# A change to a kernel

A Trainium2 kernel in raw Bass. Each change is traced through the code before it is run; then its result is given, and at the end why.

## The inputs

From the reference program:

~~~python
D_MODEL = 1024
BATCH = 1
SEQ = 256
DEPTH = 1
HGRN_HEADS = 4
HGRN_DK = 128
HGRN_DV = 128
HGRN_WIDTH = HGRN_HEADS * HGRN_DK
HGRN_CHUNK = 64
ATT_HEADS = 8
ATT_DH = 64
ATT_WIDTH = ATT_HEADS * ATT_DH
IDX_HEADS = 8
IDX_DH = 64
TOPK_MAX = 256
Q_BLOCK = 128
REL_BUCKETS = 32
REL_MAX_DIST = 128
N_EXPERTS = 32
TOP_K = 4
D_FF = 1024
SWIGLU_ALPHA = 1.702
SWIGLU_LIMIT = 7.0
MOE_BLOCK = 256
NORM_EPS = 1e-6
N_MOD = 6
IN_WIDTHS = (
    HGRN_WIDTH, HGRN_WIDTH, HGRN_HEADS * HGRN_DV, HGRN_HEADS * HGRN_DV,
    ATT_WIDTH, ATT_DH, ATT_DH,
    IDX_HEADS * IDX_DH, IDX_DH, IDX_HEADS,
    D_MODEL, D_MODEL,
)
IN_COLS = sum(IN_WIDTHS)
kernel_name = "hybrid_hgrn2_dsa_moe_adaln"
_drawn_inputs = setup_inputs
def setup_inputs(seed: int = 0) -> dict:
    key = jax.random.key(seed)
    ks = jax.random.split(key, 20)
    def nrm(k, shape, fan_in, scale=1.0):
        return jax.random.normal(k, shape, jnp.float32) * (scale * fan_in ** -0.5)
    def gain(k, shape):
        return 1.0 + 0.02 * jax.random.normal(k, shape, jnp.float32)
    return {
        "x": jax.random.normal(ks[0], (BATCH, SEQ, D_MODEL), jnp.float32),
        "c": jax.random.normal(ks[1], (BATCH, D_MODEL), jnp.float32),
        "w_ada": nrm(ks[2], (DEPTH, D_MODEL, N_MOD * D_MODEL), D_MODEL, 0.5),
        "b_ada": 0.02 * jax.random.normal(ks[3], (DEPTH, N_MOD * D_MODEL), jnp.float32),
        "norm_mix_w": gain(ks[4], (DEPTH, D_MODEL)),
        "w_in": nrm(ks[5], (DEPTH, D_MODEL, IN_COLS), D_MODEL),
        "hgrn_lb_logits": 0.5 * jax.random.normal(ks[6], (DEPTH, HGRN_WIDTH), jnp.float32),
        "hgrn_norm_w": gain(ks[7], (DEPTH, HGRN_HEADS * HGRN_DV)),
        "rel_bias": 0.5 * jax.random.normal(ks[8], (REL_BUCKETS, ATT_HEADS), jnp.float32),
        "w_proj_a": nrm(ks[9], (DEPTH, HGRN_HEADS * HGRN_DV, D_MODEL), HGRN_HEADS * HGRN_DV),
        "w_proj_b": nrm(ks[10], (DEPTH, ATT_WIDTH, D_MODEL), ATT_WIDTH),
        "w_out": nrm(ks[11], (DEPTH, D_MODEL, D_MODEL), D_MODEL),
        "norm_ffn_w": gain(ks[12], (DEPTH, D_MODEL)),
        "w_router": nrm(ks[13], (DEPTH, D_MODEL, N_EXPERTS), D_MODEL),
        "b_router": 0.01 * jax.random.normal(ks[14], (DEPTH, N_EXPERTS), jnp.float32),
        "w_mlp1": nrm(ks[15], (DEPTH, N_EXPERTS, D_MODEL, 2 * D_FF), D_MODEL),
        "b_mlp1": 0.02 * jax.random.normal(ks[16], (DEPTH, N_EXPERTS, 2 * D_FF), jnp.float32),
        "w_mlp2": nrm(ks[17], (DEPTH, N_EXPERTS, D_FF, D_MODEL), D_FF),
        "b_mlp2": 0.02 * jax.random.normal(ks[18], (DEPTH, N_EXPERTS, D_MODEL), jnp.float32),
        "final_norm_w": gain(ks[19], (D_MODEL,)),
    }
def setup_inputs(seed=0):
    import zlib
    import numpy as np
    out = dict(_drawn_inputs(seed))
    spreads = {}
    factors = {'norm_mix_w': 5.454,
     'hgrn_norm_w': 8.0,
     'norm_ffn_w': 13.903,
     'b_router': 34.135,
     'b_mlp1': 25.035,
     'b_mlp2': 64.0,
     'final_norm_w': 7.822,
     'rel_bias': 4.315}
    for name, (base, spread) in spreads.items():
        noise = np.random.default_rng([zlib.crc32(name.encode()), seed]).standard_normal(out[name].shape)
        drawn = base * np.exp(spread * noise) if base else spread * noise
        out[name] = __import__('jax').numpy.asarray(drawn.astype(out[name].dtype))
    for name, factor in factors.items():
        out[name] = (out[name] * factor).astype(out[name].dtype)
    return out
~~~

## The kernel

This version passes the check below. Parts that the changes do not touch are left out, as marked.

~~~python
import math
from contextlib import ExitStack
import concourse.bass as bass
from concourse import mybir
P = 128
F32 = mybir.dt.float32
F32R = mybir.dt.float32r
BF16 = mybir.dt.bfloat16
I32 = mybir.dt.int32
U8 = mybir.dt.uint8
ALU = mybir.AluOpType
ACT = mybir.ActivationFunctionType
AX_X = mybir.AxisListType.X
EPS = 1e-6
HGRN_H, HGRN_D = 4, 128
ATT_H, ATT_D = 8, 64
# ... lines 17 to 20 left out
SLOTS = 64
# ... lines 22 to 28 left out
HALVES = (64, 32, 16, 8, 4, 2, 1)
# ... lines 30 to 39 left out
Z_IQ, Z_IK, Z_KV, Z_QB, Z_F, Z_Q, Z_V, Z_G, Z_GATE = 0, 2, 3, 4, 6, 8, 10, 12, 14
# ... lines 41 to 49 left out
def build(nc, x, c, w_ada, b_ada, norm_mix_w, w_in, hgrn_lb_logits, hgrn_norm_w, rel_bias, w_proj_a,
          w_proj_b, w_out, norm_ffn_w, w_router, b_router, w_mlp1, b_mlp1, w_mlp2, b_mlp2,
          final_norm_w, k_ident, k_fold, k_bucket, k_masks, k_iota, k_upper, k_more, k_items, out):
    T, D = x.shape[1], x.shape[2]
    TT, KC = T // P, D // P
# ... lines 55 to 63 left out
    with ctx:
        def sem(name):
            return ctx.enter_context(nc.semaphore(name))
        def sb(name, shape, dt, stack=ctx):
            return stack.enter_context(nc.sbuf_tensor(name, shape, dt))
# ... lines 69 to 71 left out
        x_sb = sb("x_sb", [P, TT, D], F32)
        h = sb("h", [P, TT, D], F32)
        hT = sb("hT", [P, KC, T], F32)
        mod = sb("mod", [P, 3, D], F32)
        gate_f = sb("gate_f", [P, D], F32)
        norm_w = sb("norm_w", [P, D], F32)
# ... lines 78 to 80 left out
        small = sb("small", [P, 64], F32)
        lists = sb("lists", [1, 128], F32)
        lists_i = sb("lists_i", [1, 128], I32)
        mix = ExitStack()
        with mix:
            bias = sb("bias", [P, 3, ATT_H, P], F32, mix)
            relu = sb("relu", [P, 2, 512], F32, mix)
            score = sb("score", [P, TT, T], F32, mix)
            pT = sb("pT", [P, 3, ATT_H, P], F32, mix)
            decay = sb("decay", [P, HGRN_H, T], F32, mix)
            level_e = sb("level_e", [P, HGRN_H, T], F32, mix)
            level_x = sb("level_x", [P, 2, HGRN_H, T], F32, mix)
            aT = sb("aT", [P, 2, HGRN_H, P], F32, mix)
            aT_off = sb("aT_off", [P, HGRN_H, P], F32, mix)
            z = sb("z", [P, len(Z_BLOCKS), 512], F32, mix)
            acc = sb("acc", [P, 2, D], F32, mix)
            masks = sb("masks", [P, 8, P], U8, mix)
            upper = sb("upper", [P, 2, P], F32, mix)
            onw = sb("onw", [P, 512], F32, mix)
            lb = sb("lb", [P, 4, HGRN_H], F32, mix)
            wr = sb("wr", [P, KC, NE], F32, mix)
# ... lines 102 to 107 stand in the diff
        moe = ctx
        w_hi = sb("w_hi", [P, PARTS, 1024], F32R, moe)
        w_lo = sb("w_lo", [P, PARTS, 1024], F32R, moe)
# ... lines 111 to 113 left out
        h_parts = sb("h_parts", [P, TT, 3, D], BF16, moe)
        b1T = sb("b1T", [P, NE * 16], F32, moe)
        st = sb("st", [P, T], F32, moe)
# ... lines 117 to 120 left out
        sig = sb("sig", [P, 4, SLOTS], F32, moe)
# ... lines 122 to 124 left out
        yacc = hT[:, :, :].rearrange("p k t -> p (k t)").rearrange("p (a n) -> p a n", a=TT)
        ps = ctx.enter_context(nc.psum_tensor("ps", [P, 8, 512], F32))
# ... lines 127 to 130 left out
        ld_ffn = sem("ld_ffn")
# ... lines 132 to 142 left out
        sq_done = sem("sq_done")
        ln_in = sem("ln_in")
        ln_out = sem("ln_out")
        h_ready = sem("h_ready")
# ... lines 147 to 149 left out
        z_ready = sem("z_ready")
# ... lines 151 to 169 left out
        hg_exp = sem("hg_exp")
        hg_lin = sem("hg_lin")
        lvl_d = sem("lvl_d")
        lvl_e = sem("lvl_e")
        lvl_x = sem("lvl_x")
        lvl_mm = sem("lvl_mm")
        lvl_at = sem("lvl_at")
# ... lines 177 to 188 left out
        h2_ready = sem("h2_ready")
        h2_mm = sem("h2_mm")
        h2T_ready = sem("h2T_ready")
        rt_mm = sem("rt_mm")
# ... lines 193 to 200 left out
        list_mm = sem("list_mm")
        list_ready = sem("list_ready")
# ... lines 203 to 205 left out
        y_start = sem("y_start")
        parts_ready = sem("parts_ready")
# ... lines 208 to 232 left out
        fin_ready = sem("fin_ready")
# ... lines 234 to 256 left out
        w2_v = w_mlp2[0].rearrange("e (k p) n -> p e k n", p=P)
        W1_COL = [0, FF, 512, FF + 512]
        def split_count(u):
# ... lines 260 to 265 stand in the diff
            def slot_read(kind, i):
                if kind == "ada":
                    sp.wait_ge(ada_used, i + 1)
# ... lines 269 to 274 left out
            for n, (kind, i) in enumerate(stream):
# ... lines 276 to 310 left out
            sp.wait_ge(list_ready, 1)
# ... lines 312 to 316 left out
            for tt in range(TT):
                sp.wait_ge(fin_ready, tt + 1)
# ... lines 319 to 321 left out
        def _(pool):
# ... lines 323 to 336 left out
            for n in range(3):
                pool.dma_start(BADA_DST[n], bada_rows[n:n + 1, :].broadcast_to([P, D])).then_inc(ld_bada[n], 16)
            assert len(small_loads) + 3 == N_SMALL
            pool.wait_ge(brow_ready, 1)
            pool.dma_start(bias_dram, brow.rearrange("h (o j) -> h o j", o=1).broadcast_to([ATT_H, P, 384])).then_inc(brow_out, 16)
# ... lines 342 to 346 left out
            pool.wait_ge(h_ready, 2)
            for n in range(3, 6):
                pool.dma_start(BADA_DST[n], bada_rows[n:n + 1, :].broadcast_to([P, D])).then_inc(ld_bada[n], 16)
            pool.dma_start(norm_w[:, :], norm_ffn_w[0:1, :].broadcast_to([P, D])).then_inc(ld_ffn, 16)
            for tt in range(TT):
                S = (tt + 1) * P
                pool.wait_ge(score_sum, tt + 1)
                nc.gpsimd.affine_select(out=score[:, tt, 0:S], in_=score[:, tt, 0:S], compare_op=ALU.is_ge,
                                        fill=DEAD, base=tt * P, pattern=[[-1, S]],
                                        channel_multiplier=1).then_inc(score_causal, 1)
            for tt in range(TT):
                S = (tt + 1) * P
                pool.wait_ge(picked, tt + 1)
                nc.gpsimd.affine_select(out=score[:, tt, 0:S], in_=score[:, tt, 0:S], compare_op=ALU.is_ge,
                                        fill=DEAD, base=tt * P, pattern=[[-1, S]],
# ... lines 362 to 364 left out
                           b_mlp1[0].rearrange("e (c n) -> (e c) n", n=P)
                           .rearrange("(m p) n -> p m n", p=P)).then_inc(ld_b, 16)
# ... lines 367 to 372 stand in the diff
            def body(g):
                e = pool.value_load(lists_i[0:1, bass.ds(g + ITEM_E, 1)], min_val=0, max_val=NE - 1)
                pool.wait_ge(pick_ready, g * 2 + 2)
                pool.wait_ge(st_mm, g + 1)
                for tt in range(TT):
                    gate = route[:, tt, 4, bass.ds(e, 1)].broadcast_to([P, SLOTS])
                    for k in range(2):
                        nc.gpsimd.tensor_tensor(pick_g[:, tt, k * SLOTS:(k + 1) * SLOTS], pick[:, tt, :], gate,
                                                ALU.mult).then_inc(doubled, 1)
# ... lines 382 to 387 left out
        def _(a):
            a.dma_start(cc[:, 0, :], c[0].rearrange("(p j) -> p j", j=KC)).then_inc(ld_first, 16)
            a.dma_start(ident[:, :], k_ident).then_inc(ld_first, 16)
            a.dma_start(x_sb[:, :, :], x[0].rearrange("(t p) d -> p t d", p=P)).then_inc(ld_x, 16)
            a.dma_start(lb[:, 0, :], hgrn_lb_logits[0].rearrange("(h d) -> d h", d=P), allow_slow_non_contiguous=True).then_inc(ld_x, 16)
            count = [0]
            def step(ins):
                count[0] += 1
                ins.then_inc(act_step, 1)
                a.wait_ge(act_step, count[0])
            a.wait_ge(ld_first, 16 * N_FIRST)
            nc.scalar.activation(cc[:, 1, :], cc[:, 0, :], ACT.Exp, scale=-1.0).then_inc(c_exp, 1)
            a.wait_ge(ld_x, 32)
            def norm_square(tt):
                nc.scalar.activation(h[:, tt, :], x_sb[:, tt, :], ACT.Square,
                                     accum_out=small[:, 8 * tt:8 * tt + 1]).then_inc(sq_done, 1)
            def rsqrt_guess(n, lo, w):
                a.wait_ge(ln_in, n)
                step(nc.scalar.activation(small[:, lo + w:lo + 2 * w], small[:, lo:lo + w], ACT.Ln))
                nc.scalar.activation(small[:, lo + 2 * w:lo + 3 * w], small[:, lo + w:lo + 2 * w], ACT.Exp,
                                     scale=-0.5).then_inc(ln_out, 1)
            def copy_T(src_banks, dst, tt, sig):
                for g in range(2):
                    nc.scalar.activation(dst[:, 4 * g:4 * g + 4, tt * P:(tt + 1) * P],
                                         ps[:, src_banks + g, :].rearrange("p (k t) -> p k t", k=4),
                                         ACT.Copy).then_inc(sig, 1)
# ... lines 414 to 422 left out
            def evac_z(n):
                a.wait_ge(z_mm, n + 1)
                bank = ps[:, n % 2, :]
                kind = Z_BLOCKS[n][0]
                if kind == "IK":
                    nc.scalar.activation(z[0:64, n, 0:T], bank[0:64, 0:T], ACT.Copy)
                    nc.scalar.activation(z[64:128, n, 0:T], bank[0:64, 0:T], ACT.Copy)
                    nc.scalar.activation(z[:, n, T:T + 16], bank[:, T:T + 16], ACT.Copy,
                                         scale=ATT_H ** -0.5 * ATT_D ** -0.5).then_inc(z_ready, 1)
                elif kind == "KV":
                    nc.scalar.activation(z[0:64, n, 0:T], bank[0:64, 0:T], ACT.Copy)
# ... lines 434 to 440 stand in the diff
                evac_z(n)
            for u in range(8):
# ... lines 443 to 449 left out
            zf = z[:, Z_F:Z_F + 2, :].rearrange("p a n -> p (a n)")
            zq = z[:, Z_Q:Z_Q + 2, :].rearrange("p a n -> p (a n)")
            le = level_e[:, :, :].rearrange("p h t -> p (h t)")
            lx0 = level_x[:, 0, :, :].rearrange("p h t -> p (h t)")
            lx1 = level_x[:, 1, :, :].rearrange("p h t -> p (h t)")
            a.wait_ge(z_ready, 10)
# ... lines 456 to 462 stand in the diff
            evac_z(13)
            a.wait_ge(hg_lin, 1)
# ... lines 465 to 471 stand in the diff
                    if tt == 0:
                        nc.scalar.activation(bias[:, 0, hd, :], bias[:, 0, hd, :], ACT.Exp,
                                             bias=small[:, 32 + hd:33 + hd],
                                             accum_out=small[:, 48 + hd:49 + hd]).then_inc(probs_ready, 1)
                    else:
                        nc.scalar.activation(bias[:, 1:3, hd, :], bias[:, 1:3, hd, :], ACT.Exp,
                                             bias=small[:, 40 + hd:41 + hd],
                                             accum_out=small[:, 56 + hd:57 + hd]).then_inc(probs_ready, 1)
# ... lines 480 to 494 left out
            for tt in range(TT):
                a.wait_ge(o_mm, tt + 1)
                for hd in range(HGRN_H):
# ... lines 498 to 504 stand in the diff
                nc.scalar.activation(oaT[:, :, tt * P:(tt + 1) * P],
                                     ps[:, 2 + tt, :].rearrange("p (k t) -> p k t", k=4), ACT.Copy).then_inc(brT_ready, 1)
# ... lines 507 to 519 left out
            for tt in range(TT):
                a.wait_ge(rt_max, tt + 1)
                nc.scalar.activation(route[:, tt, 2, :], route[:, tt, 0, :], ACT.Exp,
                                     bias=small[:, 32 + tt:33 + tt]).then_inc(rt_exp, 1)
# ... lines 524 to 526 left out
            a.wait_ge(y_start, 1)
            a.wait_ge(parts_ready, 2)
# ... lines 529 to 532 left out
            def body(g):
# ... lines 534 to 538 left out
                def sigmoid(half):
                    a.wait_ge(glu_ready, g * 2 + (half + 1))
                    nc.scalar.activation(sig[:, :, :], glu[:, :, :], ACT.Sigmoid, scale=ALPHA).then_inc(sig_ready, 1)
                def act_hi(half):
                    a.wait_ge(a32_ready, g * 2 + (half + 1))
                    nc.scalar.activation(act[:, 4 * half:4 * half + 4, 0:SLOTS], act32[:, :, :], ACT.Copy).then_inc(ahi_ready, 1)
# ... lines 545 to 571 left out
            def st_copy(n):
                a.wait_ge(st_mm, n + 1)
                nc.scalar.activation(st[:, :], ps[:, 7, 0:T], ACT.Copy).then_inc(st_ready, 1)
# ... lines 575 to 578 left out
            a.wait_ge(list_ready, 1)
# ... lines 580 to 591 left out
        def _(v):
            count = [0]
            def step(ins):
                count[0] += 1
                ins.then_inc(dve_step, 1)
                v.wait_ge(dve_step, count[0])
            def after(sem_, n, ins):
                ins.then_inc(sem_, 1)
                v.wait_ge(sem_, n)
# ... lines 601 to 605 left out
            def ada_section(s):
# ... lines 607 to 609 left out
                for n in range(4):
# ... lines 611 to 614 left out
                    for j in range(1, KC):
                        ins = V.scalar_tensor_tensor(out=part, in0=w[:, j, :], scalar=cc[:, 1, j:j + 1], in1=part,
# ... lines 617 to 621 left out
                V.tensor_copy(small[:, 63:64], dst[:, 1023:1024]).then_inc(acc_ready, 1)
            def mod_section(s):
                v.wait_ge(ada_mm, s + 1)
                v.wait_ge(ld_bada[s], 16)
                for g in range(2):
                    dst = BADA_DST[s][:, 512 * g:512 * g + 512]
                    ins = V.tensor_tensor(dst, ps[:, 4 + g, :], dst, ALU.add)
                    if g == 0:
                        step(ins)
                    else:
                        after(mod_ready, s + 1, ins)
            def newton(n, lo, w, scale):
                val, guess, tmp = (small[:, lo + k * w:lo + (k + 1) * w] for k in range(3))
                step(V.tensor_scalar(val, val, scale, EPS, ALU.mult, ALU.add))
                V.tensor_copy(small[:, 62:63], val[:, 0:1]).then_inc(ln_in, 1)
                v.wait_ge(ln_out, n)
                r = tmp
                step(V.tensor_tensor(guess, r, r, ALU.mult))
# ... lines 640 to 667 stand in the diff
            step(V.tensor_scalar(lb[:, 2, :], lb[:, 1, :], -1.0, 1.0, ALU.mult, ALU.add))
            ada_section(2)
            v.wait_ge(z_ready, 3)
            for tt in range(TT):
                S = (tt + 1) * P
                for hp in range(4):
                    u = 4 * tt + hp
                    v.wait_ge(relu_ready, u + 1)
                    for j in range(2):
                        hd = 4 * (hp // 2) + hp % 2 + 2 * j
                        iw = z[:, Z_IK, T + 8 * tt + hd:T + 8 * tt + hd + 1]
                        src = relu[:, u % 2, j * S:(j + 1) * S]
                        dst = score[:, tt, 0:S]
                        if hp == 0 and j == 0:
                            ins = V.tensor_scalar(dst, src, iw, None, ALU.mult)
                        else:
                            ins = V.scalar_tensor_tensor(out=dst, in0=src, scalar=iw, in1=dst, op0=ALU.mult, op1=ALU.add)
# ... lines 685 to 688 left out
                V.tensor_copy(small[:, 61:62], score[:, tt, 0:1]).then_inc(score_sum, 1)
            mod_section(2)
            best = small[:, 16:24]
# ... lines 692 to 703 left out
            zf = z[:, Z_F:Z_F + 2, :].rearrange("p a n -> p (a n)")
            zq = z[:, Z_Q:Z_Q + 2, :].rearrange("p a n -> p (a n)")
            zf4 = zf.rearrange("p (h t) -> p h t", h=HGRN_H)
            zq4 = zq.rearrange("p (h t) -> p h t", h=HGRN_H)
            le = level_e[:, :, :].rearrange("p h t -> p (h t)")
            lx0 = level_x[:, 0, :, :].rearrange("p h t -> p (h t)")
            lx1 = level_x[:, 1, :, :].rearrange("p h t -> p (h t)")
            dec = decay[:, :, :].rearrange("p h t -> p (h t)")
            v.wait_ge(hg_exp, 1)
            step(V.scalar_tensor_tensor(out=dec, in0=zf, scalar=0.0, in1=le, op0=ALU.min, op1=ALU.subtract))
            after(hg_lin, 1, V.scalar_tensor_tensor(out=lx1, in0=zf, scalar=0.0, in1=le, op0=ALU.max, op1=ALU.add))
            step(V.memset(zf, 1.0))
            for hd in range(HGRN_H):
# ... lines 717 to 763 stand in the diff
                step(V.tensor_tensor(bias[:, n, :, :], bias[:, n, :, :],
                                     score[:, tt:tt + 1, s0 * P:(s0 + 1) * P].broadcast_to([P, ATT_H, P]), ALU.add))
            for tt in range(TT):
                for hp in range(4):
# ... lines 768 to 770 left out
                    hd = 4 * (hp // 2) + hp % 2
                    dst = bias[:, n0:n0 + w, hd:hd + 3:2, :]
                    src = ps[:, 2 + u % 2, 0:2 * w * P].rearrange("p (h n s) -> p n h s", h=2, n=w)
                    for k in range(w):
                        ins = V.scalar_tensor_tensor(out=dst[:, k], in0=src[:, k], scalar=ATT_D ** -0.5, in1=dst[:, k],
                                                     op0=ALU.mult, op1=ALU.add)
                        if k < w - 1:
                            step(ins)
                        else:
                            after(logit_ready, u + 1, ins)
            for tt in range(TT):
                if tt == 0:
                    step(V.tensor_reduce(small[:, 32:40], bias[:, 0, :, :], AX_X, ALU.max))
                else:
                    step(V.tensor_reduce(small[:, 16:32].rearrange("p (n h) -> p n h", n=2), bias[:, 1:3, :, :], AX_X, ALU.max))
                    step(V.tensor_tensor(small[:, 40:48], small[:, 16:24], small[:, 24:32], ALU.max))
            after(max_ready, 1, V.tensor_scalar(small[:, 32:48], small[:, 32:48], -1.0, None, ALU.mult))
            v.wait_ge(probs_ready, 16)
            step(V.reciprocal(small[:, 48:64], small[:, 48:64]))
            for tt in range(TT):
                v.wait_ge(av_mm, tt + 1)
                after(ob_ready, tt + 1, V.tensor_tensor(
                    relu[:, tt, :].rearrange("p (h d) -> p h d", h=ATT_H),
# ... lines 794 to 801 stand in the diff
            newton(3, 16, 8, 1.0 / HGRN_D)
            for tt in range(TT):
                oa = level_x[:, tt, 0:2, :].rearrange("p a t -> p (a t)")
                step(V.tensor_tensor(
                    oa.rearrange("p (h d) -> p h d", h=HGRN_H),
                    ps[:, 4 + tt, :].rearrange("p (h d) -> p h d", h=HGRN_H),
                    small[:, 32 + 4 * tt:36 + 4 * tt].rearrange("p (h o) -> p h o", o=1).broadcast_to([P, HGRN_H, P]), ALU.mult))
                step(V.tensor_tensor(oa, oa, onw[:, :], ALU.mult))
                after(oa_ready, tt + 1, V.tensor_tensor(
# ... lines 811 to 819 stand in the diff
                    v.wait_ge(proj_mm, u + 1)
                    ga, gb = (z[:, Z_GATE + 4 * k + 2 * nb:Z_GATE + 4 * k + 2 * nb + 2, 256 * tt:256 * tt + 256] for k in range(2))
                    ya, yb = (ps[:, 2 * (u % 2) + k, :].rearrange("p (a n) -> p a n", a=2) for k in range(2))
                    step(V.tensor_tensor(ga, ga, ya, ALU.mult))
                    step(V.tensor_tensor(gb, gb, yb, ALU.mult))
# ... lines 825 to 848 stand in the diff
                step(V.max(out=best, in_=wk[:, tt, 0:36]))
                after(rt_max, tt + 1, V.tensor_scalar(small[:, 32 + tt:33 + tt], best[:, 4:5], -1.0, None, ALU.mult))
                step(V.match_replace(out=wk[:, tt, 0:36], in_to_replace=best, in_values=wk[:, tt, 0:36], imm_value=PICKED))
                step(V.tensor_scalar(R[:, 3, :], wk[:, tt, 4:36], PICKED / 2, None, ALU.is_lt))
                v.wait_ge(rt_exp, tt + 1)
                step(V.tensor_tensor(R[:, 4, :], R[:, 2, :], R[:, 3, :], ALU.mult))
                step(V.tensor_reduce(small[:, 34 + tt:35 + tt], R[:, 4, :], AX_X, ALU.add))
                step(V.reciprocal(small[:, 34 + tt:35 + tt], small[:, 34 + tt:35 + tt]))
                after(rt_sel, tt + 1, V.tensor_scalar(R[:, 4, :], R[:, 4, :], small[:, 34 + tt:35 + tt], None, ALU.mult))
            v.wait_ge(pos_mm, 1)
            for tt in range(TT):
                R = route[:, tt]
                step(V.tensor_scalar(R[:, 5, :], ps[:, 1, NE * tt:NE * tt + NE], 1.0, None, ALU.add))
                step(V.tensor_tensor(R[:, 5, :], R[:, 5, :], R[:, 3, :], ALU.mult))
                step(V.tensor_scalar(R[:, 5, :], R[:, 5, :], -1.0, None, ALU.add))
# ... lines 864 to 870 stand in the diff
            step(V.tensor_copy(lists[0:1, 0:1], ps[0:1, 1, 128:129]))
            step(V.tensor_copy(lists[0:1, ITEM_E + NE:ITEM_C], ps[0:1, 1, 160:176]))
            step(V.tensor_copy(lists[0:1, ITEM_C + NE:ITEM_C + NE + 16], ps[0:1, 1, 176:192]))
            after(list_ready, 1, V.tensor_copy(lists_i[0:1, 0:ITEM_C + NE + 16], lists[0:1, 0:ITEM_C + NE + 16]))
# ... lines 875 to 888 stand in the diff
            n_more = v.value_load(lists_i[0:1, 0:1], min_val=0, max_val=MAX_MORE)
            def xs_lo(n):
                v.wait_ge(xhi_ready, n + 1)
                V.tensor_tensor(xs[:, :, SLOTS:P], ps[:, 6, :].rearrange("p (k s) -> p k s", k=KC),
                                xs[:, :, 0:SLOTS].bitcast(F32), ALU.subtract).then_inc(xs_ready, 1)
# ... lines 894 to 897 left out
            def add_y(g, n):
                v.wait_ge(sc_mm, g * 4 + (n + 1))
                dst = yacc[:, n // 2, 512 * (n % 2):512 * (n % 2) + 512]
                V.tensor_tensor(dst, dst, ps[:, 6 + n % 2, :], ALU.add).then_inc(y_added, 1)
            def body(g, e):
                def split_lo(u):
                    v.wait_ge(hi_ready, g * len(SPLIT) + split_count(u))
                    V.tensor_tensor(w_lo[:, u % PARTS, :], raw_unit(u), w_hi[:, u % PARTS, :].bitcast(F32), ALU.subtract).then_inc(lo_ready, 1)
                def swiglu_in(half):
                    v.wait_ge(sum_mm, g * 4 + (2 * half + 2))
# ... lines 908 to 911 left out
                    V.tensor_tensor(glu[:, :, :], T0, bg, ALU.add).then_inc(glu_ready, 1)
                    V.tensor_tensor(lin[:, :, :], T1, bl, ALU.add).then_inc(t_free, 1)
                    v.wait_ge(t_free, g * 2 + (half + 1))
                    V.tensor_scalar(lin[:, :, :], lin[:, :, :], 1.0 + LIMIT, 1.0 - LIMIT, ALU.min, ALU.max).then_inc(lin_ready, 1)
                def swiglu_out(half):
                    v.wait_ge(sig_ready, g * 2 + (half + 1))
                    v.wait_ge(lin_ready, g * 2 + (half + 1))
                    V.scalar_tensor_tensor(out=lin[:, :, :], in0=sig[:, :, :], scalar=SIG_LIMIT, in1=lin[:, :, :],
                                           op0=ALU.min, op1=ALU.mult).then_inc(moe_step, 1)
                    v.wait_ge(moe_step, g * 2 + (half + 1))
                    V.scalar_tensor_tensor(out=act32[:, :, :], in0=glu[:, :, :], scalar=LIMIT, in1=lin[:, :, :],
                                           op0=ALU.min, op1=ALU.mult).then_inc(a32_ready, 1)
                def act_lo(half):
                    v.wait_ge(ahi_ready, g * 2 + (half + 1))
                    V.tensor_tensor(act[:, 4 * half:4 * half + 4, SLOTS:P], act32[:, :, :],
                                    act[:, 4 * half:4 * half + 4, 0:SLOTS].bitcast(F32), ALU.subtract).then_inc(act_ready, 1)
# ... lines 928 to 966 left out
            v.wait_ge(y_added, n_more * 4 + (4 * NE + 4))
            for tt in range(TT):
# ... lines 969 to 975 stand in the diff
            tr = nc.tensor.transpose
            def ada(s):
# ... lines 978 to 980 left out
                for g in range(2):
                    last = mm(ps[:, 4 + g, :], upper[:, 1, :], acc[:, s % 2, 512 * g:512 * g + 512], start=True, stop=True)
                last.then_inc(ada_mm, 1)
            def transposes(src, bank, tt, sig):
                for k in range(KC):
                    last = tr(ps[:, bank + k // 4, P * (k % 4):P * (k % 4) + P], src[:, tt, P * k:P * k + P], ident[:, :])
                last.then_inc(sig, 1)
            pe.wait_ge(ld_small, 16 * (N_SMALL - 3))
            pe.wait_ge(ld_first, 16 * N_FIRST)
            mm(ps[0:ATT_H, 6, 0:384], relb, bucket, start=True, stop=True).then_inc(bias_mm, 1)
            ada(0)
            ada(1)
            for tt in range(TT):
                pe.wait_ge(h_ready, tt + 1)
                transposes(h, 2 * tt, tt, tr_mm)
            def z_block(n):
# ... lines 997 to 1000 left out
                else:
                    pe.wait_ge(z_ready, n - 1)
                bank = ps[:, n % 2, :]
# ... lines 1004 to 1023 left out
            pe.wait_ge(z_ready, 4)
            for u in range(8):
# ... lines 1026 to 1029 left out
                for j in range(2):
                    last = mm(ps[:, 2 + u % 2, j * S:(j + 1) * S],
                              z[lo:lo + 64, Z_IQ + r // 2, T * j + tt * P:T * j + tt * P + P],
# ... lines 1033 to 1044 left out
            zf4 = z[:, Z_F:Z_F + 2, :].rearrange("p a n -> p (a n)").rearrange("p (h t) -> p h t", h=HGRN_H)
            zq4 = z[:, Z_Q:Z_Q + 2, :].rearrange("p a n -> p (a n)").rearrange("p (h t) -> p h t", h=HGRN_H)
            pe.wait_ge(mod_ready, 6)
# ... lines 1048 to 1055 stand in the diff
                else:
                    for tt in range(TT):
                        for hd in range(HGRN_H):
                            sl = slice(tt * P, tt * P + P)
                            if n <= len(HALVES):
# ... lines 1061 to 1067 stand in the diff
                pe.wait_ge(relu_ready, 8)
                if u >= 2:
                    pe.wait_ge(logit_ready, u - 1)
                r, lo = u % 4, 64 * (u % 2)
                for j in range(2):
                    last = mm(ps[:, 2 + u % 2, j * S:(j + 1) * S],
                              z[lo:lo + 64, Z_QB + r // 2, T * j + tt * P:T * j + tt * P + P],
# ... lines 1075 to 1079 left out
            for u in range(6):
                pe.wait_ge(probs_ready, 4 * (u % 2) + 4 if u < 2 else 12 + 4 * (u % 2))
                if u >= 2:
                    pe.wait_ge(pT_ready, u - 1)
# ... lines 1084 to 1089 stand in the diff
                    for k in range(tt + 1):
                        last = mm(ps[:, 4 + tt, 64 * hd:64 * hd + 64], pT[:, tt + k, hd, :],
                                  z[:, Z_KV, T + 64 * k:T + 64 * k + 64], start=(k == 0), stop=(k == tt))
# ... lines 1093 to 1098 left out
            pe.wait_ge(lvl_at, len(HALVES) + 2)
            for tt in range(TT):
                for hd in range(HGRN_H):
                    vb, vc = Z_V + hd // 2, P * (hd % 2)
                    dst = ps[:, 4 + tt, P * hd:P * hd + P]
# ... lines 1104 to 1120 left out
            pe.wait_ge(z_ready, 22)
# ... lines 1122 to 1144 left out
            for tt in range(TT):
                pe.wait_ge(h2_ready, tt + 1)
                transposes(h, 4 + 2 * tt, tt, h2_mm)
            for tt in range(TT):
                pe.wait_ge(h2T_ready, 2 * tt + 2)
                for k in range(KC):
                    last = mm(ps[:, 2 * tt, NE * tt:NE * tt + NE], hT[:, k, tt * P:(tt + 1) * P], wr[:, k, :], start=(k == 0), stop=(k == KC - 1))
                last.then_inc(rt_mm, 1)
# ... lines 1153 to 1157 left out
            mm(ps[:, 1, 0:NE], upper[:, 0, :], route[:, 0, 3, :], start=True, stop=True)
            mm(ps[:, 1, NE:2 * NE], upper[:, 1, :], route[:, 0, 3, :], start=True, stop=False)
            mm(ps[:, 1, NE:2 * NE], upper[:, 0, :], route[:, 1, 3, :], start=False, stop=True)
            for k in range(3):
                for tt in range(TT):
                    last = mm(ps[32 * k:32 * k + 32, 1, 64:65], route[:, tt, 3, :], upper[:, 1, 0:1], start=(tt == 0), stop=(tt == 1))
            last.then_inc(pos_mm, 1)
            pe.wait_ge(flag_ready, 1)
# ... lines 1166 to 1173 stand in the diff
            pe.wait_ge(parts_ready, 2)
            pe.wait_ge(b1_ready, 1)
            n_more = pe.value_load(lists_i[0:1, 0:1], min_val=0, max_val=MAX_MORE)
            pe.nop().then_inc(w_free, PARTS)
            def turn_gates(n):
                for tt in range(TT):
                    last = tr(ps[:, 7, P * tt:P * tt + P], pick_g[:, tt, :], ident[:, :])
                last.then_inc(st_mm, 1)
            def gather(n):
                pe.wait_ge(pick_ready, n * 2 + 2)
                for k in range(KC):
                    for tt in range(TT):
                        for part in range(3):
                            last = mm(ps[:, 6, SLOTS * k:SLOTS * k + SLOTS], h_parts[:, tt, part, P * k:P * k + P], pick[:, tt, :],
# ... lines 1188 to 1268 left out
def constants():
# ... lines 1270 to 1273 left out
    half = np.arange(128) % 64
# ... lines 1275 to 1278 left out
    hot = np.zeros((32, 384), f)
    hot[bucket, np.arange(256)] = 1
    s, t = np.arange(128)[:, None], np.arange(128)[None, :]
    masks = [(s // (2 * m) == t // (2 * m)) & (s % (2 * m) < m) & (t % (2 * m) >= m) for m in HALVES]
    masks = np.stack(masks + [s == t], 1).astype(f).reshape(128, 8 * 128)
# ... lines 1284 to 1306 left out
~~~

## The check

Each version is built for the chip and then run in the instruction-level simulator with its race detector on. The run must end, and the outputs must be finite and agree with the reference within bounds. A version can fail by a data race, a semaphore race, a deadlock, NaN or inf, wrong values, a read of memory that it has not written, or a refusal by the build. The simulator fills memory that was never written with NaN and refuses most reads of bytes that still belong to an earlier tile. The race detector takes semaphore waits and drains, with what follows from them, as order. Queue order serves between TensorE's matmuls and transposes, except in the row-tile case below; on another engine it does not order a compute instruction's write after an earlier compute instruction's read, whatever the distance. It also counts as data races, when nothing orders them, two engines on one PSUM bank and 32-partition quadrant, reads included; two matmuls from different row tiles of one tiling mode into one bank and quadrant; and two Pool instructions in which different Q7 cores both read or both write the same 16 partitions, the cores being counted from each operand's start partition. A wait on an engine's compute instruction covers its earlier compute instructions. Most reads of SBUF or PSUM bytes last written under another tensor's name are refused, padding included.

## Change 1, to the kernel above

~~~diff
--- before.py
+++ after.py
@@ -102,6 +102,8 @@
             br = sb("br", [P, NE], F32, mix)
             cc = sb("cc", [P, 4, KC], F32, mix)
             more_c = sb("more_c", [96, 4], F32, mix)
+        level_es = [level_e[:, :, :].rearrange("p h t -> p (h t)"),
+                    z[:, Z_GATE:Z_GATE + 2, :].rearrange("p a n -> p (a n)")]
         bucket = pT[0:32, 0, 0:3, :].rearrange("p a n -> p (a n)")
         brow = pT[0:ATT_H, 1, 0:3, :].rearrange("p a n -> p (a n)")
         relb = pT[0:32, 2, 0, 0:ATT_H]
@@ -260,6 +262,8 @@
             return sum(n <= u for n in SPLIT)
         def wait_tile(engine, g, q):
             engine.wait_ge(raw_full[q % RING], g * (16 * TILES // RING) + 16 * (MIX_ROUNDS + q // RING + 1))
+        def level_bank(n):
+            return 4 if n % 2 == 0 else 6
         block = ctx.enter_context(nc.Block())
         @block.sync
         def _(sp):
@@ -367,6 +371,8 @@
             pool.dma_start(z[0:NE, 10:12, :].rearrange("p a n -> p (a n)"), b_mlp2[0]).then_inc(ld_b, 16)
             pool.wait_ge(h2_ready, 2)
             pool.dma_start(norm_w[:, :], final_norm_w.rearrange("(a n) -> a n", a=1).broadcast_to([P, D])).then_inc(ld_fin, 16)
+            pool.wait_ge(rt_mm, 2)
+            nc.gpsimd.memset(yacc, 0.0).then_inc(y_start, 1)
             pool.wait_ge(list_ready, 1)
             pool.wait_ge(y_start, 1)
             n_more = pool.value_load(lists_i[0:1, 0:1], min_val=0, max_val=MAX_MORE)
@@ -434,7 +440,7 @@
                     nc.scalar.activation(z[64:128, n, 0:T], bank[0:64, 0:T], ACT.Copy)
                     nc.scalar.activation(z[:, n, T:T + 128], bank[:, T:T + 128], ACT.Copy).then_inc(z_ready, 1)
                 elif kind == "GATE":
-                    nc.scalar.activation(z[:, n, :], bank, ACT.Exp, scale=-1.0).then_inc(z_ready, 1)
+                    nc.scalar.activation(z[:, n, :], bank, ACT.Sigmoid).then_inc(z_ready, 1)
                 else:
                     nc.scalar.activation(z[:, n, :], bank, ACT.Copy).then_inc(z_ready, 1)
             for n in range(6):
@@ -456,7 +462,7 @@
             step(nc.scalar.activation(le, zf, ACT.Abs))
             step(nc.scalar.activation(le, le, ACT.Exp, scale=-1.0))
             nc.scalar.activation(le, le, ACT.Ln, bias=1.0).then_inc(hg_exp, 1)
-            nc.scalar.activation(lx0, zq, ACT.Exp, scale=-1.0).then_inc(hg_exp, 1)
+            nc.scalar.activation(lx0, zq, ACT.Sigmoid).then_inc(hg_exp, 1)
             evac_z(10)
             evac_z(11)
             evac_z(12)
@@ -465,7 +471,7 @@
             nc.scalar.activation(lx1, lx1, ACT.Exp, scale=-1.0).then_inc(hg_exp, 1)
             for n in range(1 + len(HALVES)):
                 a.wait_ge(lvl_d, n + 1)
-                nc.scalar.activation(le, le, ACT.Exp).then_inc(lvl_e, 1)
+                nc.scalar.activation(level_es[n % 2], level_es[n % 2], ACT.Exp).then_inc(lvl_e, 1)
             a.wait_ge(max_ready, 1)
             for tt in range(TT):
                 for hd in range(ATT_H):
@@ -498,7 +504,7 @@
                     nc.scalar.activation(level_x[:, tt, hd, 0:P], ps[:, 4 + tt, hd * P:(hd + 1) * P], ACT.Square,
                                          accum_out=small[:, 16 + 4 * tt + hd:17 + 4 * tt + hd]).then_inc(o_sq, 1)
             a.wait_ge(z_ready, 14)
-            nc.scalar.activation(le, z[:, Z_G:Z_G + 2, :].rearrange("p a n -> p (a n)"), ACT.Exp, scale=-1.0).then_inc(hg_exp, 1)
+            nc.scalar.activation(le, z[:, Z_G:Z_G + 2, :].rearrange("p a n -> p (a n)"), ACT.Sigmoid).then_inc(hg_exp, 1)
             rsqrt_guess(3, 16, 8)
             for tt in range(TT):
                 a.wait_ge(br_mm, 2 + tt + 1)
@@ -640,28 +646,31 @@
                 step(V.tensor_tensor(guess, guess, val, ALU.mult))
                 step(V.tensor_scalar(guess, guess, -0.5, 1.5, ALU.mult, ALU.add))
                 step(V.tensor_tensor(r, r, guess, ALU.mult))
-            def norm(base, sq_n, shift, scale, sig):
-                if scale is not None:
-                    step(V.scalar_tensor_tensor(out=scale, in0=scale, scalar=1.0, in1=norm_w[:, :], op0=ALU.add, op1=ALU.mult))
-                for tt in range(TT):
-                    v.wait_ge(sq_done, sq_n + tt + 1)
-                    step(V.tensor_copy(small[:, 8 * tt + 1:8 * tt + 2], small[:, 8 * tt:8 * tt + 1]))
-                    newton(base + tt + 1, 8 * tt + 1, 1, 1.0 / D)
-                    ins = V.scalar_tensor_tensor(out=h[:, tt, :], in0=x_sb[:, tt, :], scalar=small[:, 8 * tt + 3:8 * tt + 4],
-                                                 in1=scale if scale is not None else norm_w[:, :],
-                                                 op0=ALU.mult, op1=ALU.mult)
-                    if shift is None:
-                        after(sig, tt + 1, ins)
-                    else:
-                        step(ins)
-                        after(sig, tt + 1, V.tensor_tensor(h[:, tt, :], h[:, tt, :], shift, ALU.add))
+            def rstd(base, sq_n, tt):
+                v.wait_ge(sq_done, sq_n + tt + 1)
+                step(V.tensor_copy(small[:, 8 * tt + 1:8 * tt + 2], small[:, 8 * tt:8 * tt + 1]))
+                newton(base + tt + 1, 8 * tt + 1, 1, 1.0 / D)
+            def scaled_weight(scale):
+                step(V.scalar_tensor_tensor(out=scale, in0=scale, scalar=1.0, in1=norm_w[:, :], op0=ALU.add, op1=ALU.mult))
+            def norm(tt, shift, weight, sig):
+                ins = V.scalar_tensor_tensor(out=h[:, tt, :], in0=x_sb[:, tt, :], scalar=small[:, 8 * tt + 3:8 * tt + 4],
+                                             in1=weight, op0=ALU.mult, op1=ALU.mult)
+                if shift is None:
+                    after(sig, tt + 1, ins)
+                else:
+                    step(ins)
+                    after(sig, tt + 1, V.tensor_tensor(h[:, tt, :], h[:, tt, :], shift, ALU.add))
             v.wait_ge(ld_small, 16 * (N_SMALL - 3))
             step(V.tensor_copy(masks[:, :, :].rearrange("p a n -> p (a n)"), z[:, 20:22, :].rearrange("p a n -> p (a n)")))
             ada_section(0)
             ada_section(1)
+            for tt in range(TT):
+                rstd(0, 0, tt)
             mod_section(0)
             mod_section(1)
-            norm(0, 0, mod[:, 0, :], mod[:, 1, :], h_ready)
+            scaled_weight(mod[:, 1, :])
+            for tt in range(TT):
+                norm(tt, mod[:, 0, :], mod[:, 1, :], h_ready)
             step(V.tensor_tensor(lb[:, 1, :], lb[:, 0, :], lb[:, 0, :], ALU.subtract))
             step(V.tensor_scalar(lb[:, 2, :], lb[:, 1, :], 1.0, None, ALU.add))
             step(V.tensor_tensor(lb[:, 1, :], lb[:, 2, :], lb[:, 2, :], ALU.subtract))
@@ -717,47 +726,51 @@
                 step(V.tensor_tensor_scan(level_e[:, hd, :], zf4[:, hd, :], decay[:, hd, :], 0.0, ALU.mult, ALU.add))
             step(V.tensor_copy(dec, le))
             v.wait_ge(hg_exp, 2)
-            step(V.tensor_scalar(lx0, lx0, 1.0, None, ALU.add))
-            step(V.reciprocal(lx0, lx0))
             step(V.tensor_tensor(zq, zq, lx0, ALU.mult))
             v.wait_ge(hg_exp, 3)
             for hd in range(HGRN_H):
                 step(V.tensor_scalar(zf4[:, hd, :], level_x[:, 1, hd, :], lb[:, 2, hd:hd + 1], None, ALU.mult))
             step(V.memset(aT[:, :, :, :], 0.0))
-            for n, half in enumerate((128,) + HALVES):
-                nb = T * HGRN_H // (2 * half)
-                b_v = dec.rearrange("p (n w) -> p n w", w=2 * half)
-                e_v = le.rearrange("p (n w) -> p n w", w=2 * half)
-                x_v = level_x[:, n % 2, :, :].rearrange("p h t -> p (h t)").rearrange("p (n w) -> p n w", w=2 * half)
-                k_v = zf.rearrange("p (n w) -> p n w", w=2 * half)
-                q_v = zq.rearrange("p (n w) -> p n w", w=2 * half)
-                mid = b_v[:, :, half - 1:half].broadcast_to([P, nb, half])
+            LEVELS = (128,) + HALVES
+            def blocks(t, half):
+                return t.rearrange("p (n w) -> p n w", w=2 * half)
+            def level_exponents(n):
+                half = LEVELS[n]
+                b_v, e_v = blocks(dec, half), blocks(level_es[n % 2], half)
+                mid = b_v[:, :, half - 1:half].broadcast_to([P, T * HGRN_H // (2 * half), half])
                 step(V.tensor_tensor(e_v[:, :, 0:half], mid, b_v[:, :, 0:half], ALU.subtract))
                 after(lvl_d, n + 1, V.tensor_tensor(e_v[:, :, half:], b_v[:, :, half:], mid, ALU.subtract))
+            def level_operands(n):
+                half = LEVELS[n]
+                e_v = blocks(level_es[n % 2], half)
+                x_v = blocks(level_x[:, n % 2, :, :].rearrange("p h t -> p (h t)"), half)
                 v.wait_ge(lvl_e, n + 1)
                 if n >= 2:
                     v.wait_ge(lvl_mm, n - 1)
-                step(V.tensor_tensor(x_v[:, :, 0:half], e_v[:, :, 0:half], k_v[:, :, 0:half], ALU.mult))
-                after(lvl_x, n + 1, V.tensor_tensor(x_v[:, :, half:], e_v[:, :, half:], q_v[:, :, half:], ALU.mult))
+                step(V.tensor_tensor(x_v[:, :, 0:half], e_v[:, :, 0:half], blocks(zf, half)[:, :, 0:half], ALU.mult))
+                after(lvl_x, n + 1, V.tensor_tensor(x_v[:, :, half:], e_v[:, :, half:], blocks(zq, half)[:, :, half:], ALU.mult))
+            def level_part(n):
                 v.wait_ge(lvl_mm, n + 1)
                 if n == 0:
                     after(lvl_at, 1, V.tensor_copy(aT_off[:, :, :], ps[:, 4, :].rearrange("p (h t) -> p h t", h=HGRN_H)))
-                else:
-                    for tt in range(TT):
-                        ins = V.copy_predicated(aT[:, tt, :, :], masks[:, n - 1:n, :].broadcast_to([P, HGRN_H, P]),
-                                                ps[:, 6 + tt, :].rearrange("p (h t) -> p h t", h=HGRN_H))
-                        if tt == 0:
-                            step(ins)
-                        else:
-                            after(lvl_at, n + 1, ins)
-            v.wait_ge(lvl_mm, len(HALVES) + 2)
-            for tt in range(TT):
-                ins = V.copy_predicated(aT[:, tt, :, :], masks[:, len(HALVES):len(HALVES) + 1, :].broadcast_to([P, HGRN_H, P]),
-                                        ps[:, 6 + tt, :].rearrange("p (h t) -> p h t", h=HGRN_H))
-                if tt == 0:
-                    step(ins)
-                else:
-                    after(lvl_at, len(HALVES) + 2, ins)
+                    return
+                for tt in range(TT):
+                    ins = V.copy_predicated(aT[:, tt, :, :], masks[:, n - 1:n, :].broadcast_to([P, HGRN_H, P]),
+                                            ps[:, level_bank(n) + tt, :].rearrange("p (h t) -> p h t", h=HGRN_H))
+                    if tt == 0:
+                        step(ins)
+                    else:
+                        after(lvl_at, n + 1, ins)
+            level_exponents(0)
+            level_exponents(1)
+            for n in range(len(LEVELS)):
+                level_operands(n)
+                if n + 2 < len(LEVELS):
+                    level_exponents(n + 2)
+                if n >= 1:
+                    level_part(n - 1)
+            level_part(len(LEVELS) - 1)
+            level_part(len(LEVELS))
             v.wait_ge(bias_in, 48)
             v.wait_ge(pick_causal, 2)
             for n, (tt, s0) in enumerate(((0, 0), (1, 0), (1, 1))):
@@ -794,8 +807,6 @@
                     ps[:, 4 + tt, :].rearrange("p (h d) -> p h d", h=ATT_H),
                     small[:, 48 + 8 * tt:56 + 8 * tt].rearrange("p (h o) -> p h o", o=1).broadcast_to([P, ATT_H, ATT_D]), ALU.mult))
             v.wait_ge(hg_exp, 4)
-            step(V.tensor_scalar(le, le, 1.0, None, ALU.add))
-            step(V.reciprocal(le, le))
             zg = z[:, Z_G:Z_G + 2, :]
             step(V.tensor_tensor(zg.rearrange("p a n -> p (a n)"), zg.rearrange("p a n -> p (a n)"), le, ALU.mult))
             v.wait_ge(o_sq, 8)
@@ -811,9 +822,6 @@
                     oa.rearrange("p (a n) -> p a n", a=2), oa.rearrange("p (a n) -> p a n", a=2),
                     zg[:, :, 256 * tt:256 * tt + 256], ALU.mult))
             v.wait_ge(z_ready, 22)
-            zs = z[:, Z_GATE:Z_GATE + 8, :].rearrange("p a n -> p (a n)")
-            step(V.tensor_scalar(zs, zs, 1.0, None, ALU.add))
-            step(V.reciprocal(zs, zs))
             u = 0
             for nb in range(2):
                 for tt in range(TT):
@@ -825,24 +833,33 @@
                     after(merged, u + 1, V.tensor_tensor(
                         h[:, tt, 512 * nb:512 * nb + 512].rearrange("p (a n) -> p a n", a=2), ga, gb, ALU.add))
                     u += 1
+            v.wait_ge(ld_ffn, 16)
+            scaled_weight(mod[:, 1, :])
             for n in range(4):
                 v.wait_ge(out_mm, n + 1)
                 for tt in range(TT):
                     cols = slice(256 * n, 256 * n + 256)
-                    tmp = z[:, 4 + n, 256 * tt:256 * tt + 256]
+                    tmp = z[:, 12 + n, 256 * tt:256 * tt + 256]
                     step(V.tensor_tensor(tmp, ps[:, n, 256 * tt:256 * tt + 256], mod[:, 2, cols], ALU.mult))
                     ins = V.tensor_tensor(x_sb[:, tt, cols], x_sb[:, tt, cols], tmp, ALU.add)
                     if tt == 0:
                         step(ins)
                     else:
                         after(out_used, n + 1, ins)
-            v.wait_ge(ld_ffn, 16)
-            norm(3, 2, mod[:, 0, :], mod[:, 1, :], h2_ready)
-            wk = z[:, 0, 0:128].rearrange("p (t n) -> p t n", t=TT)
+            for tt in range(TT):
+                rstd(3, 2, tt)
+                norm(tt, mod[:, 0, :], mod[:, 1, :], h2_ready)
+            for tt in range(TT):
+                rest = z[:, 6:8, :].rearrange("p a n -> p (a n)")
+                step(V.tensor_copy(h_parts[:, tt, 0, :], h[:, tt, :]))
+                step(V.tensor_tensor(rest, h[:, tt, :], h_parts[:, tt, 0, :], ALU.subtract))
+                step(V.tensor_copy(h_parts[:, tt, 1, :], rest))
+                after(parts_ready, tt + 1, V.tensor_tensor(h_parts[:, tt, 2, :], rest, h_parts[:, tt, 1, :], ALU.subtract))
+            wk = z[:, 12, 0:128].rearrange("p (t n) -> p t n", t=TT)
             step(V.memset(wk[:, :, 0:4], 3.0e38))
             for tt in range(TT):
                 R = route[:, tt]
-                best = z[:, 1, 8 * tt:8 * tt + 8]
+                best = z[:, 13, 8 * tt:8 * tt + 8]
                 v.wait_ge(rt_mm, tt + 1)
                 step(V.tensor_tensor(R[:, 0, :], ps[:, 2 * tt, NE * tt:NE * tt + NE], br[:, :], ALU.add))
                 step(V.tensor_copy(wk[:, tt, 4:36], R[:, 0, :]))
@@ -864,7 +881,7 @@
             step(V.tensor_scalar(small[0:96, 40:41], ps[0:96, 1, 64:65], more_c[:, 0:1], None, ALU.is_gt))
             after(flag_ready, 1, V.tensor_copy(small[0:96, 41:42], small[0:96, 40:41]))
             v.wait_ge(flag_mm, 1)
-            hot = z[0:96, 2, 0:16]
+            hot = z[0:96, 14, 0:16]
             step(V.tensor_scalar(hot, iota[0:96, 0:16], ps[0:96, 1, 96:97], None, ALU.is_equal))
             after(hot_ready, 1, V.tensor_scalar(hot, hot, small[0:96, 40:41], None, ALU.mult))
             v.wait_ge(list_mm, 1)
@@ -875,14 +892,6 @@
             step(V.memset(pick_g[:, :, :], 0.0))
             for tt in range(TT):
                 V.tensor_copy(pick_g[:, tt, 0:NE], route[:, tt, 4, :]).then_inc(pickg_ready, 1)
-            for tt in range(TT):
-                rest = z[:, 4 + 2 * tt:6 + 2 * tt, :].rearrange("p a n -> p (a n)")
-                step(V.tensor_copy(h_parts[:, tt, 0, :], h[:, tt, :]))
-                step(V.tensor_tensor(rest, h[:, tt, :], h_parts[:, tt, 0, :], ALU.subtract))
-                step(V.tensor_copy(h_parts[:, tt, 1, :], rest))
-                after(parts_ready, tt + 1, V.tensor_tensor(h_parts[:, tt, 2, :], rest, h_parts[:, tt, 1, :], ALU.subtract))
-            v.wait_ge(rt_mm, 2)
-            after(y_start, 1, V.memset(yacc, 0.0))
             v.wait_ge(b1_ready, 1)
             b1_lin = b1T[:, :].rearrange("p (e c) -> p e c", c=16)[:, :, 8:16]
             step(V.tensor_scalar(b1_lin, b1_lin, 1.0, None, ALU.add))
@@ -969,7 +978,9 @@
                 step(V.tensor_tensor(yacc[:, tt, :], yacc[:, tt, :], gate_f[:, :], ALU.mult))
                 after(fin_sq, tt + 1, V.tensor_tensor(x_sb[:, tt, :], x_sb[:, tt, :], yacc[:, tt, :], ALU.add))
             v.wait_ge(ld_fin, 16)
-            norm(5, 4, None, None, fin_ready)
+            for tt in range(TT):
+                rstd(5, 4, tt)
+                norm(tt, None, norm_w[:, :], fin_ready)
         @block.tensor
         def _(pe):
             mm = nc.tensor.matmul
@@ -1048,8 +1059,8 @@
             for n in range(len(HALVES) + 2):
                 if n < len(HALVES) + 1:
                     pe.wait_ge(lvl_x, n + 1)
-                if n >= 1:
-                    pe.wait_ge(lvl_at, n)
+                if n >= 2:
+                    pe.wait_ge(lvl_at, n - 1)
                 if n == 0:
                     for hd in range(HGRN_H):
                         last = mm(ps[:, 4, P * hd:P * hd + P], level_x[:, 0, hd, 0:P], level_x[:, 0, hd, P:T], start=True, stop=True)
@@ -1061,7 +1072,7 @@
                                 left = right = level_x[:, n % 2, hd, sl]
                             else:
                                 left, right = zf4[:, hd, sl], zq4[:, hd, sl]
-                            last = mm(ps[:, 6 + tt, P * hd:P * hd + P], left, right, start=True, stop=True)
+                            last = mm(ps[:, level_bank(n) + tt, P * hd:P * hd + P], left, right, start=True, stop=True)
                 last.then_inc(lvl_mm, 1)
             for u in range(8):
                 tt, S = u // 4, (u // 4 + 1) * P
@@ -1084,6 +1095,7 @@
                 for k in range(4):
                     last = tr(ps[:, 2 + u % 2, P * k:P * k + P], bias[:, u // 2, 4 * (u % 2) + k, :], ident[:, :])
                 last.then_inc(pT_mm, 1)
+            pe.wait_ge(lvl_at, len(HALVES) + 2)
             for tt in range(TT):
                 pe.wait_ge(pT_ready, 2 if tt == 0 else 6)
                 for hd in range(ATT_H):
@@ -1166,8 +1178,8 @@
             mm(ps[0:96, 1, 96:97], upper[0:96, 0, 0:96], small[0:96, 41:42], start=True, stop=True).then_inc(flag_mm, 1)
             pe.wait_ge(hot_ready, 1)
             mm(ps[0:1, 1, 128:129], small[0:96, 41:42], upper[0:96, 1, 0:1], start=True, stop=True)
-            mm(ps[0:1, 1, 160:176], more_c[:, 1:2], z[0:96, 2, 0:16], start=True, stop=True)
-            mm(ps[0:1, 1, 176:192], more_c[:, 0:1], z[0:96, 2, 0:16], start=True, stop=True).then_inc(list_mm, 1)
+            mm(ps[0:1, 1, 160:176], more_c[:, 1:2], z[0:96, 14, 0:16], start=True, stop=True)
+            mm(ps[0:1, 1, 176:192], more_c[:, 0:1], z[0:96, 14, 0:16], start=True, stop=True).then_inc(list_mm, 1)
             pe.wait_ge(h2T_ready, 4)
             for n in range(2):
                 mm(ps[:, 4 + n, :], ident[0:NE, :], z[0:NE, 10 + n, :], start=True, stop=True).then_inc(b2_mm, 1)
~~~

### Trace

1. The hunks in order.
- `level_es` is a pair: `level_e`, and z blocks 14 and 15.
- `level_bank(n)` gives 4 or 6.
- Pool gains `wait_ge(rt_mm, 2)`, a memset of `yacc` (a view of `hT`) and the increment of `y_start`.
- GATE, q and g change from Exp to Sigmoid; the DVE add-one and reciprocal pairs go.
- The level Exp runs on `level_es[n % 2]`.
- `norm` splits into `rstd`, `scaled_weight` and `norm`.
- The level loop is pipelined by two; PE waits `lvl_at` n-1 from n = 2, and a wait for `lvl_at` 9 precedes the AV matmuls.
- `tmp` moves to z 12..15, `wk` to 12, `best` to 13, `hot` to 14.
- The `h_parts` block with `parts_ready` moves before routing, with `rest` in z 6:8; the DVE memset with `y_start` is removed.

2. Sigmoid. The old path formed exp(-x), added 1 and took the reciprocal, which is sigmoid(x). q, g and gates each lose exactly that pair. The last reader of `zs` in that form is gone too, so the values agree.

3. Does the `level_es` ping-pong lose an order? DVE runs exponents 0 and 1, then operands(0), exponents(2), operands(1), exponents(3), part(0), and so on. ACT's Exp n waits for `lvl_d` n+1, whose second write follows a stepped first write. operands(n) waits for `lvl_e` n+1, and exponents(n+2) comes after its `after(lvl_x, n + 1, ...)`. At n = 5 exponents(7) writes buffer 1 after operands(5) has completed; at n = 6 and 7 none is issued. Each buffer has one owner at a time. For z 14 and 15, the gate blocks: level ACT work precedes `a.wait_ge(max_ready, 1)`, which DVE raises after the levels. Evacuations printed before the loop stop at 13, and the later ones sit in unseen lines; none printed clashes.

4. Level PSUM banks. Level 0 uses bank 4, level 1 banks 6 and 7, level 2 banks 4 and 5, level 3 banks 6 and 7, level 8 banks 4 and 5. Level 2 waits for `lvl_at` 1, so part(0) has read bank 4. Level 8 waits for `lvl_at` 7, so part(6) has left banks 4 and 5. While DVE reads part(1) in banks 6 and 7, TensorE may write level 2 in banks 4 and 5. The Trainium skill's PSUM page makes a collision a matter of bank and quadrant, and these banks differ. AV then writes bank 4 only after `lvl_at` 9, so part(8) is done.

5. Can this pipeline lock? Level n needs `lvl_x` n+1 up to n = 7, and part(n-2) from n = 2. operands(2) needs `lvl_mm` 1, issued after operands(0). part(7) needs `lvl_mm` 8 and part(8) needs 9; PE makes nine increments. `lvl_at` ends at 9, one per part 0..8. There is no cycle. `level_x[n % 2]` is rewritten after `lvl_mm` n-1, which is level n-2 finished.

6. `norm` split. `rstd` for both tokens uses columns 8*tt+1 to 8*tt+3, which are disjoint. `newton` numbers 1 and 2 stay in order. Whether ACT places a transpose copy between the two guesses is unseen; nothing printed shows a cycle. `scaled_weight` before the out loop follows `ld_ffn`, loaded by Pool after `h_ready` 2, and writes only `mod[:, 1, :]`.

7. z reuse. `tmp` at 12+n covers g and gate blocks; their readers are stepped DVE operations that precede it. `hot` at block 14 is written on DVE, and both PE matmuls now name block 14 after `hot_ready`. `rest` in 6:8 is shared by both tokens, but `after(parts_ready, tt + 1, ...)` waits for its last read before reuse. The `b_mlp1` staging address is unseen.

8. `yacc` memset on Pool. It waits for `rt_mm` 2, so both router matmuls have finished reading `hT`. DVE's `add_y` has no `y_start` wait of its own. Is it ordered? It waits for `sc_mm`; the scatter needs `st`, which ACT copies after its own `a.wait_ge(y_start, 1)`. That chain orders memset before add.

9. What else did moving `parts_ready` and `y_start` take away? Previously DVE raised `list_ready` by the copy into `lists_i`, later raised `parts_ready` 1 and 2, and then `y_start`. So `parts_ready` 2 implied that `lists_i` was written. Now `parts_ready` 2 is raised before `wk` is even set, and `y_start` comes from Pool after only `rt_mm` 2.

10. Readers of `lists_i`. SP has `sp.wait_ge(list_ready, 1)`. Pool has `pool.wait_ge(list_ready, 1)`. ACT has `a.wait_ge(list_ready, 1)`. DVE waited on its own copy. PE has only:
`pe.wait_ge(parts_ready, 2)`, `pe.wait_ge(b1_ready, 1)`, then `n_more = pe.value_load(lists_i[0:1, 0:1], ...)`.
From `list_mm` to that load every line stands in the diff or the print: `h2T_ready` 4, two b2 matmuls, `parts_ready`, `b1_ready`. None of them is `list_ready`.

11. Is the load ordered through something earlier? PE's latest wait on DVE's routing chain is `hot_ready` 1. After it PE issues `list_mm`, and only then does DVE copy `lists` columns and finally convert to `lists_i`. So `hot_ready` lies before the write. `h2T_ready` belongs to the earlier transposes. `parts_ready` 2 lies before routing.

12. Could `b1_ready` close it? DVE waits for it and Pool cannot reach PSUM, so its likely producer is ACT, in unseen lines 524 to 526 before its waits for `y_start` and `parts_ready`. Both those waits formerly carried `list_ready`; neither does now. ACT's printed `list_ready` wait comes later, at line 579. If the unseen increment sits before it, no chain exists. The two 512-column b2 matmuls may well make PE late enough to read the right value, yet that is timing, not order. The overview page of the Trainium skill states that engines have separate instruction streams synchronized only through semaphores.

13. Weighing. Levels, banks, sigmoid and the memset hold on the printed lines. The lost order is the PE load of `lists_i` against DVE's write of the same SBUF word, present on every schedule unless an unseen ACT wait restores it. A stale count could follow, but the detector should report the unordered pair first. The forecast is a data race.

Verdict before the run: it fails with a data race (chance of passing: 17 in 100).

### Result

The version read memory that it had not written, or went out of bounds.

~~~text
RuntimeError: Attempt to read data for sbuf tensor lists_i (id: 19) accessed memory that's uninitialized
~~~

## Trying a fix

Steps 9 to 11 found this fault. The message names `lists_i`, the tensor that TensorE loads its item count from after `parts_ready` 2; that load ran before the DVE copy counted by `list_ready`. TensorE needs a wait for `list_ready` 1 directly before its `value_load`.

~~~diff
--- before.py
+++ after.py
@@ -1186,4 +1186,5 @@
             pe.wait_ge(parts_ready, 2)
             pe.wait_ge(b1_ready, 1)
+            pe.wait_ge(list_ready, 1)
             n_more = pe.value_load(lists_i[0:1, 0:1], min_val=0, max_val=MAX_MORE)
             pe.nop().then_inc(w_free, PARTS)
~~~

`list_ready` reaches 1 when the DVE conversion into `lists_i` completes, so the new wait orders write before load. DVE needs only `list_mm` for it, which TensorE issues earlier, so no cycle arises. Other engines already wait for `list_ready`. What remains is a second order that `parts_ready` or `y_start` used to carry in left-out lines, such as the `b1T` path or the bank of its transposes, and the reuse of z blocks; a pass is likelier than not. Chance of passing: 66 in 100.

The patched version passed the check.

The pass confirms the missing wait on TensorE, and the patched version cures the fault by ordering the load after the copy; it was not run on a chip. The pipelining and the earlier `h_parts` block stay. What it gives up is that TensorE can no longer pass its load before `list_ready` 1. The forecast's risks about the `b1T` path and transposes were guesses at left-out lines. No other printed load lacks this wait.

## Why change 1 failed

The rule is that engines have their own instruction streams and synchronize only through semaphores, as the overview page of the Trainium skill states; a wait carries only what was ordered before the increments it counts. Before the change DVE raised `parts_ready` after the completed conversion, so TensorE's old wait protected the load. On a chip too (not run) the order is missing, and TensorE could take a stale extra-item count from SBUF.

The trace in hindsight. Steps 9 to 11 reached the cause. Step 13 went wrong in ranking the outcome: "the detector should report the unordered pair first". That was assumed. `lists_i` has one printed writer, and the check refuses a read of memory that was never written. TensorE's remaining work after `list_mm` is two b2 matmuls and its waits, with the producer of `b1_ready` not printed, against four successive DVE copies, each waited for. A load that comes early meets unwritten bytes and is refused as a read.

Step 12 erred the other way: the two matmuls "may well make PE late enough to read the right value" was stated without counting the DVE copies, and the run went the opposite way.

Step 7 says of the g and gate blocks that "their readers are stepped DVE operations". That is incomplete: ScalarE's Sigmoid also reads `z[:, Z_G:Z_G + 2, :]`. DVE waits for it with `v.wait_ge(hg_exp, 4)` before it writes `tmp`, so the reuse is still ordered.

Step 8's chain from `y_start` to `add_y` rests in part on scatter lines that are not printed. No second fault showed in the run of the patched version.

To carry over. When a block that raises a semaphore moves earlier, list every wait on that semaphore and what else the old position guaranteed. For a buffer with a single writer, an unordered early reader can surface as an uninitialized read rather than a race.
